# A change to a kernel

A Trainium2 kernel in raw Bass. Each change is traced through the code before it is run; then its result is given, and at the end why.

## The inputs

From the reference program:

~~~python
D_MODEL = 1024
BATCH = 1
SEQ = 512
DEPTH = 1
DEC_BATCH = 1
DEC_SEQ = 1024
PAST_LEN = 128
ATT_HEADS = 4
ATT_QK_DIM = 64
ATT_V_DIM = 2 * ATT_QK_DIM
ATT_WIDTH = ATT_HEADS * ATT_V_DIM
Q_BLOCK = 128
HG_HEADS = 4
HG_K = 128
HG_V = 128
HG_WIDTH = HG_HEADS * HG_V
HG_CHUNK = 64
MIX_WIDTH = ATT_WIDTH + HG_WIDTH
IN_SPLITS = (ATT_HEADS * 2 * ATT_QK_DIM, ATT_HEADS * 2 * ATT_QK_DIM, ATT_WIDTH,
             HG_HEADS * HG_K, HG_HEADS * HG_K, HG_HEADS * HG_K, HG_WIDTH, HG_WIDTH)
IN_WIDTH = sum(IN_SPLITS)
N_EXPERTS = 16
EC_CAPACITY = 2
EXPERT_FF = 1024
EPS = 1e-6
kernel_name = 'hybrid_diffattn_hgrn2_ec_encoder'
_drawn_inputs = setup_inputs
def setup_inputs(seed: int = 0) -> dict:
    key = jax.random.key(seed)
    ks = jax.random.split(key, 20)
    nrm = jax.random.normal
    f32 = jnp.float32
    return {
        'x_prompt': nrm(ks[0], (BATCH, SEQ, D_MODEL), f32),
        'x_sample': nrm(ks[1], (DEC_BATCH, DEC_SEQ, D_MODEL), f32),
        'norm_mix_g': 1.0 + 0.02 * nrm(ks[2], (DEPTH, D_MODEL), f32),
        'w_in': nrm(ks[3], (DEPTH, D_MODEL, IN_WIDTH), f32) * D_MODEL ** -0.5,
        'lambda_q1': 0.1 * nrm(ks[4], (DEPTH, ATT_QK_DIM), f32),
        'lambda_k1': 0.1 * nrm(ks[5], (DEPTH, ATT_QK_DIM), f32),
        'lambda_q2': 0.1 * nrm(ks[6], (DEPTH, ATT_QK_DIM), f32),
        'lambda_k2': 0.1 * nrm(ks[7], (DEPTH, ATT_QK_DIM), f32),
        'diff_subln_g': 1.0 + 0.02 * nrm(ks[8], (DEPTH, ATT_V_DIM), f32),
        'hgrn_lb': 0.5 * nrm(ks[9], (DEPTH, 2, HG_HEADS * HG_K), f32),
        'hgrn_norm_g': 1.0 + 0.02 * nrm(ks[10], (DEPTH, HG_V), f32),
        'w_out': nrm(ks[11], (DEPTH, MIX_WIDTH, D_MODEL), f32) * MIX_WIDTH ** -0.5,
        'norm_ffn_g': 1.0 + 0.02 * nrm(ks[12], (DEPTH, D_MODEL), f32),
        'w_router': nrm(ks[13], (DEPTH, D_MODEL, N_EXPERTS), f32) * D_MODEL ** -0.5,
        'w_gate': nrm(ks[14], (DEPTH, N_EXPERTS, D_MODEL, EXPERT_FF), f32) * D_MODEL ** -0.5,
        'w_up': nrm(ks[15], (DEPTH, N_EXPERTS, D_MODEL, EXPERT_FF), f32) * D_MODEL ** -0.5,
        'w_down': nrm(ks[16], (DEPTH, N_EXPERTS, EXPERT_FF, D_MODEL), f32) * EXPERT_FF ** -0.5,
        'final_norm_g': 1.0 + 0.02 * nrm(ks[17], (D_MODEL,), f32),
    }
def setup_inputs(seed=0):
    import zlib
    import numpy as np
    out = dict(_drawn_inputs(seed))
    spreads = {}
    factors = {'lambda_k1': 3.092,
     'lambda_q2': 3.058,
     'diff_subln_g': 4.29,
     'hgrn_norm_g': 4.728,
     'norm_ffn_g': 4.133,
     'final_norm_g': 2.872}
    for name, (base, spread) in spreads.items():
        noise = np.random.default_rng([zlib.crc32(name.encode()), seed]).standard_normal(out[name].shape)
        drawn = base * np.exp(spread * noise) if base else spread * noise
        out[name] = __import__('jax').numpy.asarray(drawn.astype(out[name].dtype))
    for name, factor in factors.items():
        out[name] = (out[name] * factor).astype(out[name].dtype)
    return out
~~~

## The kernel

This version passes the check below. Parts that the changes do not touch are left out, as marked.

~~~python
from contextlib import ExitStack, contextmanager
from dataclasses import dataclass
import numpy as np
import concourse.bass as bass
from concourse import mybir
F32 = mybir.dt.float32
F32R = mybir.dt.float32r
I32 = mybir.dt.int32
U32 = mybir.dt.uint32
ALU = mybir.AluOpType
ACT = mybir.ActivationFunctionType
AX_X = mybir.AxisListType.X
P = 128
D = 1024
DT = D // P
BLK = 512
BC = BLK // P
HEADS = 4
QK = 64
T_SAMPLE, T_PROMPT = 1024, 512
N_TOK = T_SAMPLE + T_PROMPT
COL_AQ, COL_AK, COL_AV, COL_HQ, COL_HFF, COL_HFB, COL_HI, COL_HG = range(0, 8 * BLK, BLK)
HALF = DT // 2
CUTS = 2
EXPERTS = 16
# ... lines 26 to 32 left out
GROUPS = [(0, T_SAMPLE // 2), (96, T_SAMPLE // 2), (64, T_PROMPT)]
CHOICE_ROWS = 112
BIG = 3.0e38
def level_masks():
# ... lines 37 to 40 left out
    for k in range(1, 6):
        half = 1 << (k - 1)
        pair = (s // (2 * half) == t // (2 * half)) & (s // half != t // half)
# ... lines 44 to 52 left out
        self.sem, self.end = sem, 0
class Signal:
    def __init__(self, line, per, ahead=True, times=HEADS):
        self.sem, self.per = line.sem, per
        self.fresh = ahead and line.end == 0
        self.start = per if self.fresh else line.end
        line.end = self.start + times * per
    def at(self, i, k):
        return i * self.per + (self.start + k + 1)
    def last(self, i):
        return self.at(i, self.per - 1)
class Uses:
    def __init__(self, uses):
        self.uses = uses
    def before(self, i, name):
        n = [u[0] for u in self.uses].index(name)
        _, signal, k = self.uses[n - 1]
        return signal.sem, signal.at(i if n else i - 1, k)
@contextmanager
def semaphores(nc, prefix):
    made = {}
    def sem(name):
        if name not in made:
            made[name] = Line(nc.alloc_semaphore(f"{prefix}_{name}"))
        return made[name]
# ... lines 78 to 82 left out
        self.eng, self.cells, self.constant, self.count = eng, cells, constant[:, 0:1], 0
    def __call__(self, part=slice(None)):
# ... lines 85 to 87 left out
class Rounds:
    def __init__(self, sem, table, shares, index):
        self.sem, self.table, self.shares, self.index = sem, table, shares, index
        of = lambda first, last: slice(GROUPS[first][0], GROUPS[last][0] + EXPERTS)
# ... lines 92 to 101 left out
    def step(self, dve, n):
        rows, column, what = self.steps[n]
# ... lines 104 to 112 left out
            dve.match_replace(table, eight, table, -2.0).then_inc(self.sem, 1)
def start_signals(eng, signals):
    for s in signals:
        if s.fresh:
            eng.sem_inc(s.sem, s.start)
def build(nc, x_s, x_p, g_mix, w_in, lq1, lk1, lq2, lk2, subln, lb_cols, hg_norm, w_out, g_ffn,
# ... lines 119 to 124 stand in the diff
        banks = [psum[:, b * BLK:(b + 1) * BLK] for b in range(8)]
        ident = keep("ident", [P, P])
        aff = keep("aff", [CHOICE_ROWS, T_SAMPLE // 2])
        shares, index = keep("shares", [CHOICE_ROWS, P]), keep("index", [CHOICE_ROWS, P], U32)
# ... lines 129 to 135 stand in the diff
        finish(nc, g_final, minus_half, y_dram, out_p, out_s)
class Constants:
    def __init__(self, nc, ctx, sem, ident, minus_half, aff, shares, ins):
        keep = lambda name, shape: ctx.enter_context(nc.sbuf_tensor(name, shape, F32))
        self.ins, self.ident, self.minus_half, self.aff, self.shares = ins, ident, minus_half, aff, shares
        self.slope_cols = keep("slope_cols", [P, 2, HEADS])
# ... lines 142 to 149 left out
        self.ident_in, self.loaded, self.exps = plain("ident_in"), plain("loaded"), plain("const_exps")
        self.halved, self.filled, self.chain = plain("halved"), plain("filled"), plain("const_chain")
        self.FILLED, self.CHAINED = 2 * HEADS + 2, 9
    def load_ident(self, sp):
        sp.dma_start(self.ident[:], self.ins["ident"]).then_inc(self.ident_in, 16)
    def loads(self, sp):
        for n, name in enumerate(("lq1", "lk1", "lq2", "lk2")):
            sp.dma_start(self.lam_in[:, n, :], self.ins[name][0].partition_broadcast(P)).then_inc(self.loaded, 16)
        sp.dma_start(self.lb_raw[:], self.ins["lb_cols"]).then_inc(self.loaded, 16)
        sp.dma_start(self.att_g[:], self.ins["subln"].rearrange("o p -> p o")).then_inc(self.loaded, 16)
        sp.dma_start(self.hg_g[:], self.ins["hg_norm"].rearrange("o p -> p o")).then_inc(self.loaded, 16)
    def halves(self, pool):
        pool.memset(self.minus_half[:], -0.5).then_inc(self.halved, 1)
        pool.wait_ge(self.halved, 1)
    def gpsimd(self, pool):
        for h in range(HEADS):
            slope = 2.0 ** (-8.0 * (h + 1) / HEADS)
            pool.memset(self.slope_cols[:, 0, h:h + 1], QK ** -0.5 / slope).then_inc(self.filled, 1)
            pool.memset(self.slope_cols[:, 1, h:h + 1], -slope).then_inc(self.filled, 1)
        pool.memset(self.aff[:], -1.0).then_inc(self.filled, 1)
        pool.memset(self.shares[:], 0.0).then_inc(self.filled, 1)
    def scalar(self, act):
        act.wait_ge(self.chain, 3)
        act.activation(self.lam_exp[:], self.lam_sum[:], ACT.Exp).then_inc(self.exps, 1)
        act.activation(self.lb_e[:], self.lb_r[:], ACT.Exp).then_inc(self.exps, 1)
        act.wait_ge(self.filled, self.FILLED)
    def tensor(self, pe):
        pass
    def vector(self, dve):
        chain, att_g, lb, lb_e, lb_r = self.chain, self.att_g, self.lb, self.lb_e, self.lb_r
        dve.wait_ge(self.loaded, 7 * 16)
        for n in range(2):
            dve.tensor_tensor_reduce(out=self.lam_prod[:, n, :], in0=self.lam_in[:, 2 * n, :],
                                     in1=self.lam_in[:, 2 * n + 1, :], scale=1.0, scalar=0.0,
                                     op0=ALU.mult, op1=ALU.add,
                                     accum_out=self.lam_sum[:, n:n + 1]).then_inc(chain, 1)
        dve.tensor_tensor(lb_r[:], self.lb_raw[:], self.lb_raw[:], ALU.subtract).then_inc(chain, 1)
        dve.wait_ge(self.exps, 2)
        dve.scalar_tensor_tensor(self.neg_lam[:], self.lam_exp[:, 1:2], -LAM_INIT, self.lam_exp[:, 0:1],
                                 ALU.add, ALU.subtract).then_inc(chain, 1)
        dve.reciprocal(lb_r[:], lb_e[:]).then_inc(chain, 1)
        dve.tensor_scalar(att_g[:], att_g[:], 1.0 - LAM_INIT, None, ALU.mult).then_inc(chain, 1)
        dve.wait_ge(chain, 5)
        dve.tensor_tensor(lb_e[:], lb_e[:], lb_r[:], ALU.mult).then_inc(chain, 1)
        dve.wait_ge(chain, 7)
        dve.tensor_tensor(lb[:], lb_e[:], lb_e[:], ALU.subtract).then_inc(chain, 1)
        dve.wait_ge(chain, 8)
        dve.tensor_scalar(self.one_minus_lb[:], lb[:], -1.0, 1.0, ALU.mult, ALU.add).then_inc(chain, 1)
        dve.wait_ge(chain, self.CHAINED)
        dve.wait_ge(self.filled, self.FILLED)
# ... lines 200 to 202 left out
class Heads:
    proj: object
    stages: tuple
    loads: object
    tensor: object
    scalar: object
    vector: object
    gpsimd: object
    signals: dict
def overlay(nc, ctx, size, layouts):
# ... lines 213 to 216 left out
    ctx.enter_context(nc.sbuf_tensor(f"held_{next(iter(layouts[0]))}", [P, size // 4], F32))
    return made
def mixer_memory(nc, ctx):
    sb = lambda name, shape, dt=F32: ctx.enter_context(nc.sbuf_tensor(name, shape, dt))
    s, p, o = Memory(), Memory(), Memory()
    T, TP, KB = T_SAMPLE, T_PROMPT, 1024
# ... lines 223 to 226 left out
    fend = [sb(f"fend_{d}", [P, T // P]) for d in "fb"]
    table = sb("table", [P, 2 * T - P])
    land = sb("land", [P, 3, T])
    low_raw = sb("w_raw", [P, 3, HALF, P])
    o.router = sb("router", [P, DT, EXPERTS])
    s.mixT = sb("mixT", [P, 2 * HEADS, T])
    for m in (s, p):
        m.v, m.k_rows, m.normed, m.squares, m.w_hi, m.w_lo, m.small, m.small_n = v, k_rows, normed, squares, w_hi, w_lo, small, small_n
        m.fend, m.dist = fend, table
        m.masks = table[:, 0:12 * 32].rearrange("p (k t) -> p k t", t=32)
        m.masked = table[:, 12 * 32:36 * 32].rearrange("p (n k t) -> p n k t", n=2, t=32)
        m.diag = table[:, 36 * 32:40 * 32].rearrange("p (n t) -> p n t", t=32)
# ... lines 239 to 251 stand in the diff
        {"mixT_p": ([P, 2 * HEADS, TP], F32), **{f"{name}{d}_p": ([P, TP], F32) for name in ("q", "k", "f1", "state") for d in range(2)}},
        {"mixT_held": ([P, 2 * HEADS, TP], F32), "h2_0": ([P, D], F32), "h2_1": ([P, D], F32), "h2T": ([P, DT, P], F32), "junk_o": ([P, D], F32)}))
    for m, of, end in ((s, of_s, ""), (p, of_p, "_p")):
        m.q, m.k, m.f1 = ([of[f"{name}{d}{end}"] for d in range(2)] for name in ("q", "k", "f1"))
        m.state = [of[f"state{d}{end}"][:].rearrange("p (n c) -> p n c", c=P) for d in range(2)]
    m_state = of_s
    p.mixT = of_p["mixT_p"]
    o.h2, o.h2T, o.junk = [of_o["h2_0"], of_o["h2_1"]], of_o["h2T"], of_o["junk_o"]
    of_h, of_a, of_p, of_o = overlay(nc, ctx, 24 * KB, (
        {"land3": ([P, T], F32), "land4": ([P, T], F32), "w_raw_s": ([P, 2, HALF, P], F32), "gate": ([P, T], F32),
         "at": ([P, T // P, P], F32), "fup": ([P, 2, BLK], F32)},
        {f"{name}{n}": ([P, T], F32R) for name in ("q_hi", "q_lo", "k_both") for n in range(2)},
        {"gate_p": ([P, TP], F32), "at_p": ([P, TP // P, P], F32), "fup_p": ([P, 2, BLK], F32),
         **{f"{name}{n}_p": ([P, TP], F32R) for name in ("q_hi", "q_lo", "k_both") for n in range(2)}},
        {"x1_0": ([P, D], F32), "x1_1": ([P, D], F32), "xr_0": ([P, D], F32), "xr_1": ([P, D], F32), "g_row_o": ([P, D], F32)}))
    s.land = [land[:, n, :] for n in range(3)] + [of_h["land3"], of_h["land4"]]
    p.land = [land[:, n // 2, n % 2 * TP:(n % 2 + 1) * TP] for n in range(5)]
    s.w_raw = [low_raw[:, n, :, :] for n in range(3)] + [of_h["w_raw_s"][:, n, :, :] for n in range(2)]
    for m, of, end in ((s, of_h, ""), (p, of_p, "_p")):
        m.gate, m.at = of[f"gate{end}"], of[f"at{end}"]
        m.fup = [of[f"fup{end}"][:, d, :] for d in range(2)]
    for m, of, end in ((s, of_a, ""), (p, of_p, "_p")):
        m.q_hi, m.q_lo, m.k_both = ([of[f"{name}{n}{end}"] for n in range(2)] for name in ("q_hi", "q_lo", "k_both"))
# ... lines 275 to 289 stand in the diff
    H = len(mem.h)
# ... lines 291 to 298 stand in the diff
    def tensor(pe):
        def body(step):
            kind, t = step
            if kind == "turn":
                if g == 0 and t == 0:
                    pe.wait_ge(consts.ident_in, 16)
# ... lines 305 to 313 stand in the diff
                    mm.then_inc(turned.sem, 1)
        return body
    def scalar(act):
        def body(step):
            kind, t = step
            if kind == "square":
                act.wait_ge(x_in[t].sem, x_in[t].last(0))
# ... lines 321 to 326 stand in the diff
                    act.copy(mem.hT_hi[:, 4 * b:4 * b + 4, t * P:(t + 1) * P], chunked(bank(t, b))).then_inc(hi_done.sem, 1)
        return body
    def vector(dve):
        def body(step):
            kind, t = step
            if kind == "square":
                dve.wait_ge(squared.sem, squared.at(0, t))
                dve.tensor_scalar(ms[:, t:t + 1], ss[:, t:t + 1], 1.0 / D, EPS, ALU.mult, ALU.add).then_inc(summed.sem, 1)
            elif kind == "scale":
                if t == 0:
                    dve.wait_ge(g_in.sem, g_in.last(0))
                dve.wait_ge(powed.sem, powed.at(0, t))
                if t >= H:
# ... lines 340 to 346 stand in the diff
                    dve.tensor_tensor(mem.hT_lo[part], chunked(bank(t, b)), mem.hT_hi[part].bitcast(F32),
                                      ALU.subtract).then_inc(lo_done.sem, 1)
        return body
    def gpsimd(pool):
        def body(step):
            kind, t = step
            if kind == "square":
# ... lines 354 to 360 stand in the diff
        self.w = w_in.rearrange("(n p) c -> p n c", p=P)
        self.NB = T // BLK
        self.units = 2 * len(cols)
        self.by_dve = by_dve
        self.raw_in = [Signal(sem(f"w_in{s}"), 16 * (self.units // ring)) for s in range(ring)]
        self.hi = Signal(sem("w_hi"), self.units)
        self.lo = Signal(sem("w_lo"), self.units)
        self.summed = Signal(sem("summed"), self.units * self.NB)
        self.land_act = Signal(sem("land_act"), len(cols) * self.NB)
# ... lines 370 to 383 left out
    def load(self, sp, j, column, u):
        part = self.w[:, (u % 2) * HALF:(u % 2 + 1) * HALF, self.cols[u // 2]:self.cols[u // 2] + BLK]
        src = part[:, :, 0:P] if column is None else part[:, :, P:][:, :, bass.ds(column, P)]
        if self.before and column is None and u < self.ring:
            if u < self.before.ring:
                last = self.before.units - self.before.ring + u
                sp.wait_ge(self.before.lo.sem, self.before.lo.at(HEADS - 1, last))
            else:
                sp.wait_ge(self.before.summed.sem, self.before.summed.last(HEADS - 1))
        sp.wait_ge(self.lo.sem, self.lo.at(j, u - self.ring))
        sp.dma_start(self.mem.w_raw[u % self.ring], src).then_inc(self.raw_in[u % self.ring].sem, 16)
    def split_hi(self, act, j, u, first):
        if self.before and first and u < 2:
            last = self.before.units - 2 + u
            act.wait_ge(self.before.summed.sem, self.before.summed.at(HEADS - 1, self.before.NB * (last + 1) - 1))
        arrived = self.raw_in[u % self.ring]
        act.wait_ge(arrived.sem, arrived.at(j, 16 * (u // self.ring) + 15))
        act.wait_ge(self.summed.sem, self.summed.at(j, self.NB * (u - 1) - 1))
        act.copy(self.mem.w_hi[:, u % 2, :, :], self.mem.w_raw[u % self.ring]).then_inc(self.hi.sem, 1)
    def split_lo(self, dve, j, u):
        dve.wait_ge(self.hi.sem, self.hi.at(j, u))
        dve.tensor_tensor(self.mem.w_lo[:, u % 2, :, :], self.mem.w_raw[u % self.ring],
                          self.mem.w_hi[:, u % 2, :, :].bitcast(F32), ALU.subtract).then_inc(self.lo.sem, 1)
    def multiply(self, pe, j, u, b, part, first):
        tile, half = divmod(u, 2)
        mem = self.mem
# ... lines 410 to 412 left out
        if half == 0 and part == 0:
            bank = self.bank_of(tile, b)
            if self.before and first and self.uses[bank].uses[0][0] == (tile, b):
                pe.wait_ge(*self.before.uses[bank].before(HEADS, self.before.uses[bank].uses[0][0]))
            if self.rows and first and u == 0 and b == 0:
                pe.wait_ge(self.rows.sem, self.rows.last(0))
            pe.wait_ge(*self.uses[bank].before(j, (tile, b)))
# ... lines 420 to 425 left out
        if part == CUTS - 1:
            mm.then_inc(self.summed.sem, 1)
    def piece(self, n):
        u, b, part = n // (CUTS * self.NB), n // CUTS % self.NB, n % CUTS
# ... lines 430 to 435 left out
def beside(slots, proj, lead=0):
# ... lines 437 to 440 left out
    for step in slots:
# ... lines 442 to 450 left out
    for step in slots:
# ... lines 452 to 457 left out
def spread(host, filler, counted):
    total = sum(map(counted, host))
    out, done, passed = [], 0, 0
    for step in host:
        out.append(step)
        passed += counted(step)
        upto = len(filler) * passed // total
        out += filler[done:upto]
        done = upto
    return out
def turning(NT, pairs):
    out = [("square", 0), ("square", 1)]
    for t in range(NT + pairs - 1):
        if t + 2 < NT:
            out.append(("square", t + 2))
        if t < NT:
            out += [("scale", t), ("turn", t)]
        if t >= pairs - 1:
# ... lines 476 to 493 stand in the diff
    into_attention = lambda step: step[0] == "h" and step[1][0] not in ("squares", "mean")
    joined = []
    for h, a in ((h_s, a_s), (h_p, a_p)):
        pieces = [("a", step) for step in a.stages[0] if step != ("take",)]
# ... lines 498 to 511 stand in the diff
                    body(step, i, i + 1)
# ... lines 513 to 520 stand in the diff
                if kind == "h":
                    h[g](step, HEADS - 1, None)
                else:
                    a[g](step, None, 0)
            heads(a[g], ats.stages[1])
            if g == 0:
# ... lines 527 to 534 stand in the diff
            if kind == "a":
                a[1](step, HEADS - 1, None)
            else:
                tile(step)
        for step in o_tiles:
            tile(step)
    with nc.Block() as block:
        @block.sync
        def _(sp):
            load, load_g = n_s.loads
            load(sp, 0)
            load(sp, 1)
            consts.load_ident(sp)
            load_g(sp)
# ... lines 549 to 580 stand in the diff
    NT, NB = T // P, T // BLK
    ident, lb, one_minus_lb, hg_g, carried, minus_half = (
        consts.ident, consts.lb, consts.one_minus_lb, consts.hg_g, consts.carried, consts.minus_half)
    X, FAR, TURN = banks[0:4], banks[4], banks[5]
    V, Q, FF_, FB, G = range(5)
    proj = Projection(sem, T, [COL_HI, COL_HQ, COL_HFF, COL_HFB, COL_HG], 5, [Q, G], banks[6:8], w_in, mem,
                      after and after.proj, rows.signals["lo_done"])
# ... lines 588 to 623 left out
    stages = beside([("none",)], proj), beside(slots, proj, NB), slots
# ... lines 625 to 630 left out
        for step in slots:
# ... lines 632 to 649 left out
    chunked = lambda bank: bank[:].rearrange("p (n c) -> p n c", c=P)
    def halves(tile, b, half):
        return tile[:, b * BLK:(b + 1) * BLK].rearrange("p (n a l) -> p n a l", a=2, l=half)
    def products(d, b, k):
        if k == 0:
            return mem.f1[d][:, b * BLK:(b + 1) * BLK]
        if k == 7:
            return mem.fend[d][:, b * BC:(b + 1) * BC]
        at = BLK - (BLK >> (k - 1))
        return mem.fup[d][:, at:at + (BLK >> k)]
# ... lines 660 to 668 stand in the diff
        sp.dma_start(mem.masks[:], masks_in).then_inc(mask_in, 16)
        with sp.Fori(0, HEADS - 1) as i:
            column = sp.snap(i * P)
            for u in range(proj.units):
                proj.load(sp, i + 1, column, u)
    def tensor(pe):
        start_signals(pe, [proj.summed, v_turned, *level_read, k_turned, added, o_summed, o_turned])
        def body(step, i, j):
# ... lines 677 to 681 left out
            elif kind == "v_rows":
                b = step[1]
                pe.wait_ge(proj.land_act.sem, proj.land_act.at(i, NB * V + b))
# ... lines 685 to 721 left out
            elif kind == "k_rows":
                d, b = step[1:]
                bank, uses = X[kt_bank(d, b)], x_uses[kt_bank(d, b)]
# ... lines 725 to 730 left out
            elif kind == "state":
                d, b = step[1:]
                bank, uses = X[ds_bank(d, b)], x_uses[ds_bank(d, b)]
# ... lines 734 to 768 left out
    def scalar(act):
        start_signals(act, [proj.hi, proj.land_act, q_taken, v_rows, far_placed, k_rows, squared])
        taken = {V: v_turned, Q: q_taken, FF_: gates, FB: gates, G: gate_taken}
        def body(step, i, j):
# ... lines 773 to 785 left out
            elif kind == "start":
# ... lines 787 to 789 left out
                for d in range(2):
                    act.copy(mem.q[d][:, 0:T], mem.land[Q][:, 0:T]).then_inc(q_taken.sem, 1)
            elif kind == "v_rows":
# ... lines 793 to 795 left out
                act.copy(mem.v[:, b * BC:(b + 1) * BC, :], chunked(TURN)).then_inc(v_rows.sem, 1)
            elif kind == "diag":
# ... lines 798 to 807 left out
                act.copy(at[64:128, :, 0:64], far[64:128, :, 32:96]).then_inc(far_placed.sem, 1)
            elif kind == "k_rows":
# ... lines 810 to 812 left out
                act.copy(mem.k_rows[:, b * BC:(b + 1) * BC, :], chunked(X[kt_bank(d, b)])).then_inc(k_rows.sem, 1)
# ... lines 814 to 823 left out
    def vector(dve):
        start_signals(dve, [proj.lo, proj.land_dve, gates, *updated, masked, summed_up, *state, mean,
                            normed, mixed])
        def level(d, b, k, i):
# ... lines 828 to 831 left out
            half = 1 << (k - 1)
# ... lines 833 to 835 left out
            late, early = (1, 0) if d == 0 else (0, 1)
# ... lines 837 to 839 left out
            dve.tensor_tensor(kk[:, :, early, :], kk[:, :, early, :],
                              f[:, :, late:late + 1].to_broadcast([P, n, half]),
                              ALU.mult).then_inc(updated[d].sem, 1)
        def body(step, i, j):
            kind = step[0]
            if kind == "split":
                proj.split_lo(dve, j, step[1])
            elif kind == "land" and step[1] in (Q, G):
                n = step[1]
                for b in range(NB):
                    dve.wait_ge(proj.land_act.sem, proj.land_act.at(j, NB * n + b))
                    part = mem.land[n][:, b * BLK:(b + 1) * BLK]
                    dve.tensor_tensor(part, proj.banks[proj.bank_of(n, b)][:], part,
# ... lines 853 to 858 stand in the diff
                    dve.wait_ge(k_made.sem, k_made.last(i - 1))
                    dve.tensor_scalar(mem.f1[d][:, 0:T], mem.land[n][:, 0:T],
                                      one_minus_lb[:, bass.ds(i + d * HEADS, 1)],
                                      lb[:, bass.ds(i + d * HEADS, 1)], ALU.mult,
                                      ALU.add).then_inc(gates.sem, 1)
# ... lines 864 to 957 left out
    signals = {"v_turned": v_turned, "q_taken": q_taken, "gates": gates, "gate_taken": gate_taken, "squared": squared,
               "mixed": mixed, "o_summed": o_summed, "summed_up": summed_up, "placed": placed}
    return Heads(proj, stages, loads, tensor, scalar, vector, gpsimd, signals)
def attention(sem, g, T, w_in, dist_in, consts, banks, mem, before):
    plain, sem = sem, lambda name: plain(f"a_{name}")
    NT, NB = T // P, T // BLK
    ident, slope_cols, neg_lam, att_g, carried, minus_half = (
# ... lines 965 to 967 left out
    proj = Projection(sem, T, [COL_AQ, COL_AK, COL_AV], 3, [], banks[6:8], w_in, mem, before.proj)
# ... lines 969 to 972 left out
    summed = Signal(sem("o_summed"), NT)
# ... lines 974 to 989 left out
    last = proj.units * NB
# ... lines 991 to 1020 left out
    stages = first, beside_at(slots, proj), alone
# ... lines 1022 to 1024 left out
    for step in slots:
# ... lines 1026 to 1032 left out
    chunked = lambda bank: bank[:].rearrange("p (n c) -> p n c", c=P)
# ... lines 1034 to 1044 left out
    def loads(sp):
        start_signals(sp, proj.raw_in)
        for u in range(proj.units):
            proj.load(sp, 0, None, u)
        for held in (before.signals["summed_up"], before.signals["placed"]):
            sp.wait_ge(held.sem, held.last(HEADS - 1))
        sp.dma_start(mem.dist[:], dist_in).then_inc(dist_ready, 16)
        with sp.Fori(0, HEADS - 1) as i:
            column = sp.snap(i * P)
            for u in range(proj.units):
                proj.load(sp, i + 1, column, u)
# ... lines 1056 to 1104 left out
    def scalar(act):
        start_signals(act, [proj.hi, proj.land_act, k_first, q_first, v_rows, exped, w_rows, squared])
        def body(step, i, j):
# ... lines 1108 to 1110 left out
            elif kind == "land":
# ... lines 1112 to 1119 left out
                for b in range(NB):
                    act.wait_ge(proj.summed.sem, proj.summed.at(j, (2 * n + 1) * NB + b))
                    to, of = mem.land[n][:, b * BLK:(b + 1) * BLK], proj.banks[proj.bank_of(n, b)]
# ... lines 1123 to 1162 left out
    def vector(dve):
        carry = Carrier(dve, carried[0], minus_half)
        start_signals(dve, [proj.lo, slopes, taken, biased, ratio, weighed, scales, rescaled, normed, mixed])
        def body(step, i, j):
# ... lines 1167 to 1188 left out
            elif kind == "scores":
# ... lines 1190 to 1194 left out
                psum = mem.pairs[m][:, 0:T] if NB == 2 else score_banks(t, m)[0][:]
# ... lines 1196 to 1242 left out
    def gpsimd(pool):
        start_signals(pool, [powed])
        def body(step, i, j):
            kind = step[0]
            if kind == "mean":
                b = step[1]
                pool.wait_ge(scales.sem, scales.at(i, 4 * b + 3))
                pool.wait_ge(normed.sem, normed.at(i, b - 1))
                pool.tensor_tensor(rstd[:, 0:BC], ms[:, 8:8 + BC], minus_half[:, 0:BC], ALU.pow).then_inc(powed.sem, 1)
        return body
# ... lines 1253 to 1255 left out
def project_out(sem, xs, w_out, g_ffn, w_router, consts, banks, mem, aff, shares, index, h2_dram, y_dram, before):
    NT = N_TOK // P
    ident, minus_half = consts.ident, consts.minus_half
    plain = lambda name: sem(f"o_{name}").sem
    RAW = len(mem.raw)
    w_in = [plain(f"w_in{s}") for s in range(RAW)]
    x_in = [plain(f"x_in{s}") for s in range(2)]
    g_in, r_in = plain("g_in"), plain("r_in")
# ... lines 1264 to 1267 left out
    turned, h_turned, logits = plain("turned"), plain("h_turned"), plain("logits")
# ... lines 1269 to 1274 left out
    chunked = lambda bank: bank[:].rearrange("p (n c) -> p n c", c=P)
# ... lines 1276 to 1278 left out
        group, at = divmod(t, BC)
# ... lines 1280 to 1282 left out
    tiles = []
    for t in range(NT + 1):
        if t + 1 < NT:
            tiles.append(("split", 2 * t + 2))
# ... lines 1287 to 1293 left out
            tiles.append(("rows", t))
        if t + 1 < NT:
            tiles.append(("split", 2 * t + 3))
# ... lines 1297 to 1310 left out
    def loads(sp):
# ... lines 1312 to 1336 left out
    def tensor(pe):
        def body(step):
            kind, t = step[0:2]
            if kind == "sum":
                half = step[2]
# ... lines 1342 to 1388 left out
    def scalar(act):
        def body(step):
            kind, t = step[0:2]
            if kind == "split":
# ... lines 1393 to 1397 left out
                tile, half = divmod(u, 2)
# ... lines 1399 to 1426 left out
    def gpsimd(pool):
        def body(step):
            kind, t = step[0:2]
            if kind == "norm":
                pool.wait_ge(mean, t + 1)
                pool.tensor_tensor(rstd[:, t:t + 1], ms[:, t:t + 1], minus_half[:, 0:1], ALU.pow).then_inc(powed, 1)
        return body
    def vector(dve):
        def body(step):
            kind, t = step[0:2]
            if kind == "split":
                u = t
                dve.wait_ge(m_hi, u + 1)
                tile, half = divmod(u, 2)
# ... lines 1441 to 1447 left out
            elif kind == "rows":
# ... lines 1449 to 1453 left out
                for h in range(2):
                    part = slice(h * BLK, (h + 1) * BLK)
# ... lines 1456 to 1484 left out
def choose(nc, ctx, ident, banks, shares, index):
    index_cols = ctx.enter_context(nc.sbuf_tensor("index_cols", [P, 2, EXPERTS], I32))
    gate_cols = ctx.enter_context(nc.sbuf_tensor("gate_cols", [P, 2, EXPERTS], F32))
    with ExitStack() as c:
        sem = c.enter_context(semaphores(nc, "c"))
        sb = lambda name, shape, dt=F32: c.enter_context(nc.sbuf_tensor(name, shape, dt))
# ... lines 1491 to 1493 left out
        filled, turned_back, found, turned, taken = (sem(s).sem for s in ("filled", "turned_back", "found", "turned", "taken"))
        one, two, three = (slice(first, first + EXPERTS) for first, _ in GROUPS)
        eights = lambda t: t.rearrange("p (n e) -> p n e", e=TOP)
        with nc.Block() as block:
            @block.gpsimd
            def _(pool):
                pool.memset(index_f[:], 0.0).then_inc(filled, 1)
            @block.scalar
            def _(act):
# ... lines 1503 to 1505 left out
            def _(dve):
# ... lines 1507 to 1529 left out
            def _(pe):
# ... lines 1531 to 1534 left out
def experts(nc, ctx, w_gate, w_up, w_down, ident, minus_half, psum, banks, index_cols, gate_cols, h2_dram, y_dram):
    RAW, PARTS, PAIRS, UNITS = 8, 4, EXPERTS // 2, 3 * DT
    Q = DT // 2
    with ExitStack() as c:
        sem = c.enter_context(semaphores(nc, "e"))
        sb = lambda name, shape, dt=F32: c.enter_context(nc.sbuf_tensor(name, shape, dt))
# ... lines 1541 to 1561 left out
        turned = Signal(sem("turned"), 2 * 4)
# ... lines 1563 to 1572 left out
        def half(p, stage):
# ... lines 1574 to 1581 left out
        def pair_steps(i, last):
# ... lines 1583 to 1585 left out
            for p in range(2):
                for n in range(UNITS):
                    ahead = n + PARTS - 1
# ... lines 1589 to 1616 left out
        with nc.Block() as block:
            @block.sync
            def _(sp):
                start_signals(sp, raw_in)
                def loads(i):
                    for p in range(2):
                        e = sp.snap(2 * i + p)
                        for n in range(UNITS):
                            sp.wait_ge(lo.sem, lo.at(i, p * UNITS + n - RAW))
                            s = n % RAW
                            if n < 4 * Q:
                                w, h = (w_gate, w_up)[n // Q % 2], n // (2 * Q)
                                at = (n % Q) * 2 * P
                                src = w[0, bass.ds(e, 1), at:at + 2 * P, h * BLK:(h + 1) * BLK].rearrange("e (a p) f -> p (e a) f", p=P)
                                to = raw[:, s, :].rearrange("p (a f) -> p a f", f=BLK)
                            else:
                                at = (n - 4 * Q) * P
                                src, to = w_down[0, bass.ds(e, 1), at:at + P, :].rearrange("e p f -> p e f"), raw[:, s:s + 1, :]
                            sp.dma_start(to, src).then_inc(raw_in[s].sem, 16)
# ... lines 1636 to 1638 left out
            def _(pe):
# ... lines 1640 to 1694 left out
            def _(act):
                start_signals(act, [hi, x_hi_made, gate_first, up_first, silued, hid_hi_made, scaled_low, scaled_s])
                def body(kind, i, p, n=None):
# ... lines 1698 to 1721 left out
                    elif kind == "silu":
                        for e in (4 * p + 2 * n, 4 * p + 2 * n + 1):
                            act.wait_ge(gate_sum.sem, gate_sum.at(i, e))
                            part = silu[:, 2 * (e % 4):2 * (e % 4) + 2, :]
                            act.activation(part, part, ACT.Silu).then_inc(silued.sem, 1)
                    elif kind == "high":
                        act.wait_ge(used.sem, used.at(i, p * UNITS - 1))
                        for e in (4 * p + 2 * n, 4 * p + 2 * n + 1):
                            part = (slice(None), slice(2 * (e % 4), 2 * (e % 4) + 2), slice(None))
# ... lines 1731 to 1746 left out
            def _(dve):
                start_signals(dve, [lo, x_lo_made, gate_sum, up_sum, product, hid_lo_made, scaled_p])
                def body(kind, i, p, n=None):
# ... lines 1750 to 1753 left out
                    elif kind == "turn":
                        for b, bank in enumerate(half((p - 1) % 2, "turn")):
                            dve.wait_ge(x_hi_made.sem, x_hi_made.at(i, 4 * p + b))
                            tiles = slice(2 * b, 2 * b + 2)
# ... lines 1758 to 1836 left out
def finish(nc, g_final, minus_half, y_dram, out_p, out_s):
    NT = N_TOK // P
    SLOTS_Y = 4
    with ExitStack() as c:
        lines = c.enter_context(semaphores(nc, "f"))
        sem = lambda name: lines(name).sem
        sb = lambda name, shape: c.enter_context(nc.sbuf_tensor(name, shape, F32))
        y, out, junk, g_row = sb("y", [P, SLOTS_Y, D]), sb("out", [P, SLOTS_Y, D]), sb("junk", [P, D]), sb("g_row", [P, D])
        ss, ms, rstd = sb("ss", [P, NT]), sb("ms", [P, NT]), sb("rstd", [P, NT])
        y_in, y_out = [sem(f"y_in{s}") for s in range(SLOTS_Y)], [sem(f"y_out{s}") for s in range(SLOTS_Y)]
        g_in, squared, mean, powed, normed = sem("g_in"), sem("squared"), sem("mean"), sem("powed"), sem("normed")
# ... lines 1848 to 1911 left out
~~~

## The check

Each version is built for the chip and then run in the instruction-level simulator with its race detector on. The run must end, and the outputs must be finite and agree with the reference within bounds. A version can fail by a data race, a semaphore race, a deadlock, NaN or inf, wrong values, a read of memory that it has not written, or a refusal by the build. The simulator fills memory that was never written with NaN and refuses most reads of bytes that still belong to an earlier tile. The race detector takes semaphore waits and drains, with what follows from them, as order. Queue order serves between TensorE's matmuls and transposes, except in the row-tile case below; on another engine it does not order a compute instruction's write after an earlier compute instruction's read, whatever the distance. It also counts as data races, when nothing orders them, two engines on one PSUM bank and 32-partition quadrant, reads included; two matmuls from different row tiles of one tiling mode into one bank and quadrant; and two Pool instructions in which different Q7 cores both read or both write the same 16 partitions, the cores being counted from each operand's start partition. A wait on an engine's compute instruction covers its earlier compute instructions. Most reads of SBUF or PSUM bytes last written under another tensor's name are refused, padding included.

## Change 1, to the kernel above

~~~diff
--- before.py
+++ after.py
@@ -119,6 +119,7 @@
           w_router, w_gate, w_up, w_down, g_final, masks_in, dist_in, ident_in, out_p, out_s):
     h2_dram = nc.dram_tensor("h2_rows", (N_TOK, D), F32, kind="Internal").ap()
     y_dram = nc.dram_tensor("y_rows", (N_TOK, D), F32, kind="Internal").ap()
+    turned_dram = nc.dram_tensor("turned_rows", (D, T_PROMPT), F32, kind="Internal").ap()
     with ExitStack() as whole:
         keep = lambda name, shape, dt=F32: whole.enter_context(nc.sbuf_tensor(name, shape, dt))
         psum = whole.enter_context(nc.psum_tensor("psum", [P, 8 * BLK], F32))
@@ -129,7 +130,7 @@
         minus_half = keep("minus_half", [P, BC])
         with ExitStack() as mixer:
             mix(nc, mixer, x_s, x_p, g_mix, w_in, lq1, lk1, lq2, lk2, subln, lb_cols, hg_norm, w_out, g_ffn, w_router,
-                masks_in, dist_in, ident_in, ident, minus_half, psum, banks, aff, shares, index, h2_dram, y_dram)
+                masks_in, dist_in, ident_in, ident, minus_half, psum, banks, aff, shares, index, h2_dram, y_dram, turned_dram)
         with ExitStack() as ffn:
             index_cols, gate_cols = choose(nc, ffn, ident, banks, shares, index)
             experts(nc, ffn, w_gate, w_up, w_down, ident, minus_half, psum, banks, index_cols, gate_cols, h2_dram, y_dram)
@@ -239,13 +240,12 @@
     o.w_hi, o.w_lo, o.small = w_hi, w_lo, small_o
     of_s, of_p, of_o = overlay(nc, ctx, 64 * KB, (
         {"hT_hi": ([P, DT, T], F32R), "hT_lo": ([P, DT, T], F32R)},
-        {"hP_hi": ([P, DT, TP], F32R), "hP_lo": ([P, DT, TP], F32R), "x_rows_p": ([P, 4, T], F32), "h_row_p": ([P, T], F32),
-         "g_row_p": ([P, T], F32), "junk_p": ([P, T], F32), "w_raw_p": ([P, 2, HALF, P], F32)},
+        {"hP_hi": ([P, DT, TP], F32R), "hP_lo": ([P, DT, TP], F32R), "hP_raw": ([P, DT, TP], F32), "w_raw_p": ([P, 2, HALF, P], F32)},
         {"wo_hi": ([P, DT, D], F32R), "wo_lo": ([P, DT, D], F32R)}))
     s.hT_hi, s.hT_lo = of_s["hT_hi"], of_s["hT_lo"]
     p.hT_hi, p.hT_lo = of_p["hP_hi"], of_p["hP_lo"]
     o.wo_hi, o.wo_lo = of_o["wo_hi"], of_o["wo_lo"]
-    p.xt, p.h, p.g_row, p.junk = [of_p["x_rows_p"][:, n, :] for n in range(4)], [of_p["h_row_p"]], of_p["g_row_p"], of_p["junk_p"]
+    p.hT_raw = of_p["hP_raw"]
     p.w_raw = [low_raw[:, n, :, :] for n in range(3)] + [of_p["w_raw_p"][:, n, :, :] for n in range(2)]
     of_s, of_p, of_o = overlay(nc, ctx, 32 * KB, (
         {f"{name}{d}": ([P, T], F32) for name in ("q", "k", "f1", "state") for d in range(2)},
@@ -275,15 +275,19 @@
     s.xt = [land[:, n, :] for n in range(3)] + [of_h["land3"], s.q[0], s.q[1], s.k[0], s.k[1]]
     s.h = [s.f1[0], s.f1[1]]
     s.g_row, s.junk = (m_state[f"state{d}"] for d in range(2))
+    spare = [s.mixT[:, n, :] for n in range(2 * HEADS)]
+    p.xt, p.h, p.g_row, p.junk = spare[0:4], spare[4:6], s.g_row, s.junk
+    p.turned = [tile.rearrange("p (n c) -> p n c", c=P) for tile in spare[6:8]]
     o.raw = [land[:, n, :] for n in range(3)]
     o.x1, o.xr, o.g_row = [of_o["x1_0"], of_o["x1_1"]], [of_o["xr_0"], of_o["xr_1"]], of_o["g_row_o"]
     o.mixT = [s.mixT[:, :, t * P:(t + 1) * P] for t in range(T // P)] + [p.mixT[:, :, t * P:(t + 1) * P] for t in range(TP // P)]
     return s, p, o
-def normalise(sem, g, T, x, g_mix, consts, tiles, mem, before):
+def normalise(sem, g, T, x, g_mix, consts, tiles, mem, before=None, turned_dram=None):
     NT = T // P
     signal = lambda name, per: Signal(sem(f"n_{name}"), per, ahead=False, times=1)
     x_in = [signal(f"x_in{t}", 16) for t in range(NT)]
-    g_in = signal("g_in", 16)
+    g_in = before.signals["g_in"] if before else signal("g_in", 16)
+    stored = [sem(f"n_stored{s}").sem for s in range(2)]
     squared, powed, scaled, summed = (signal(name, NT) for name in ("squared", "powed", "scaled", "summed"))
     turned, hi_done, lo_done = (signal(name, 2 * NT) for name in ("turned", "hi_done", "lo_done"))
     ss, ms, rstd = (mem.small_n[:, n, :] for n in range(3))
@@ -291,8 +295,6 @@
     bank = lambda t, b: tiles[t % len(tiles)][b]
     chunked = lambda bank: bank[:].rearrange("p (n c) -> p n c", c=P)
     def load(sp, t):
-        if before and t == 0:
-            sp.wait_ge(before.proj.summed.sem, before.proj.summed.last(HEADS - 1))
         sp.dma_start(mem.xt[t][:], x[t * P:(t + 1) * P, :]).then_inc(x_in[t].sem, 16)
     def load_g(sp):
         sp.dma_start(mem.g_row[:], g_mix[0].partition_broadcast(P)).then_inc(g_in.sem, 16)
@@ -305,9 +307,10 @@
                 pe.wait_ge(scaled.sem, scaled.at(0, t))
                 for b in range(2):
                     if t >= len(tiles):
-                        pe.wait_ge(lo_done.sem, lo_done.at(0, 2 * (t - len(tiles)) + b))
+                        read = hi_done if before else lo_done
+                        pe.wait_ge(read.sem, read.at(0, 2 * (t - len(tiles)) + b))
                     elif before:
-                        pe.wait_ge(before.proj.land_act.sem, before.proj.land_act.last(HEADS - 1))
+                        pe.wait_ge(before.signals["lo_done"].sem, before.signals["lo_done"].last(0))
                     for n in range(4):
                         mm = pe.transpose(bank(t, b)[:, n * P:(n + 1) * P],
                                           mem.h[t % H][:, (4 * b + n) * P:(4 * b + n + 1) * P], consts.ident[:])
@@ -321,6 +324,15 @@
                 if t:
                     act.wait_ge(squared.sem, squared.at(0, t - 1))
                 act.activation(mem.junk[:], mem.xt[t][:], ACT.Square, accum_out=ss[:, t:t + 1]).then_inc(squared.sem, 1)
+            elif kind == "split" and before:
+                if t >= 2:
+                    act.wait_ge(stored[t % 2], 16 * (t // 2))
+                for b in range(2):
+                    act.wait_ge(turned.sem, turned.at(0, 2 * t + b))
+                    act.copy(mem.turned[t % 2][:, 4 * b:4 * b + 4, :], chunked(bank(t, b))).then_inc(hi_done.sem, 1)
+                act.wait_ge(hi_done.sem, hi_done.at(0, 2 * t + 1))
+                act.dma_start(turned_dram.rearrange("(n p) c -> p n c", p=P)[:, :, t * P:(t + 1) * P],
+                              mem.turned[t % 2]).then_inc(stored[t % 2], 16)
             elif kind == "split":
                 for b in range(2):
                     act.wait_ge(turned.sem, turned.at(0, 2 * t + b))
@@ -340,7 +352,7 @@
                     dve.wait_ge(turned.sem, turned.at(0, 2 * (t - H) + 1))
                 dve.scalar_tensor_tensor(mem.h[t % H][:], mem.xt[t][:], rstd[:, t:t + 1], mem.g_row[:],
                                          ALU.mult, ALU.mult).then_inc(scaled.sem, 1)
-            elif kind == "split":
+            elif kind == "split" and not before:
                 for b in range(2):
                     dve.wait_ge(hi_done.sem, hi_done.at(0, 2 * t + b))
                     part = (slice(None), slice(4 * b, 4 * b + 4), slice(t * P, (t + 1) * P))
@@ -354,7 +366,32 @@
                 pool.wait_ge(summed.sem, summed.at(0, t))
                 pool.tensor_tensor(rstd[:, t:t + 1], ms[:, t:t + 1], consts.minus_half[:, 0:1], ALU.pow).then_inc(powed.sem, 1)
         return body
-    return Heads(None, (), (load, load_g), tensor, scalar, vector, gpsimd, {"lo_done": lo_done})
+    return Heads(None, (), (load, load_g), tensor, scalar, vector, gpsimd, {"lo_done": lo_done, "g_in": g_in, "stored": stored})
+def unpack(sem, turned_dram, mem, before):
+    QUARTERS = DT // 2
+    loaded = [sem(f"u_loaded{q}").sem for q in range(QUARTERS)]
+    hi_done, lo_done = (Signal(sem(f"u_{name}"), QUARTERS, ahead=False, times=1) for name in ("hi_done", "lo_done"))
+    of = lambda tile, q: tile[:, 2 * q:2 * q + 2, :]
+    def loads(sp):
+        sp.wait_ge(before.proj.summed.sem, before.proj.summed.last(HEADS - 1))
+        for q in range(QUARTERS):
+            sp.dma_start(of(mem.hT_raw, q), of(turned_dram.rearrange("(n p) c -> p n c", p=P), q)).then_inc(loaded[q], 16)
+    def scalar(act):
+        def body(step):
+            q = step[1]
+            act.wait_ge(loaded[q], 16)
+            act.copy(of(mem.hT_hi, q), of(mem.hT_raw, q)).then_inc(hi_done.sem, 1)
+        return body
+    def vector(dve):
+        def body(step):
+            q = step[1]
+            dve.wait_ge(hi_done.sem, hi_done.at(0, q))
+            dve.tensor_tensor(of(mem.hT_lo, q), of(mem.hT_raw, q), of(mem.hT_hi, q).bitcast(F32),
+                              ALU.subtract).then_inc(lo_done.sem, 1)
+        return body
+    nothing = lambda eng: lambda step: None
+    return Heads(None, ([("unpack", q) for q in range(QUARTERS)],), loads, nothing, scalar, vector, nothing,
+                 {"lo_done": lo_done})
 class Projection:
     def __init__(self, sem, T, cols, ring, by_dve, banks, w_in, mem, before=None, rows=None):
         self.cols, self.ring, self.mem, self.banks, self.before, self.rows = cols, ring, mem, banks, before, rows
@@ -476,18 +513,19 @@
             out.append(("split", t - pairs + 1))
     return out
 def mix(nc, ctx, x_s, x_p, g_mix, w_in, lq1, lk1, lq2, lk2, subln, lb_cols, hg_norm, w_out, g_ffn, w_router,
-        masks_in, dist_in, ident_in, ident, minus_half, psum, banks, aff, shares, index, h2_dram, y_dram):
+        masks_in, dist_in, ident_in, ident, minus_half, psum, banks, aff, shares, index, h2_dram, y_dram, turned_dram):
     sem = ctx.enter_context(semaphores(nc, "m"))
     consts = Constants(nc, ctx, sem, ident, minus_half, aff, shares,
                        {"ident": ident_in, "lq1": lq1, "lk1": lk1, "lq2": lq2, "lk2": lk2, "lb_cols": lb_cols,
                         "subln": subln, "hg_norm": hg_norm})
     mem_s, mem_p, mem_o = mixer_memory(nc, ctx)
     mem_s.pairs = [psum[:, 0:2 * BLK], psum[:, 2 * BLK:4 * BLK]]
-    n_s = normalise(sem, 0, T_SAMPLE, x_s, g_mix, consts, (banks[0:2], banks[2:4]), mem_s, None)
+    n_s = normalise(sem, 0, T_SAMPLE, x_s, g_mix, consts, (banks[0:2], banks[2:4]), mem_s)
+    n_p = normalise(sem, 1, T_PROMPT, x_p, g_mix, consts, (banks[0:2], banks[2:4]), mem_p, n_s, turned_dram)
     h_s = hgrn(sem, 0, T_SAMPLE, w_in, masks_in, consts, banks, mem_s, None, n_s)
     a_s = attention(sem, 0, T_SAMPLE, w_in, dist_in, consts, banks, mem_s, h_s)
-    n_p = normalise(sem, 1, T_PROMPT, x_p, g_mix, consts, (banks[6:8],), mem_p, a_s)
-    h_p = hgrn(sem, 1, T_PROMPT, w_in, masks_in, consts, banks, mem_p, a_s, n_p)
+    u_p = unpack(sem, turned_dram, mem_p, a_s)
+    h_p = hgrn(sem, 1, T_PROMPT, w_in, masks_in, consts, banks, mem_p, a_s, u_p)
     a_p = attention(sem, 1, T_PROMPT, w_in, dist_in, consts, banks, mem_p, h_p)
     o = project_out(sem, (x_s, x_p), w_out, g_ffn, w_router, consts, banks, mem_o, aff, shares, index, h2_dram, y_dram, a_p)
     o_weights, o_tiles = o.stages
@@ -498,14 +536,18 @@
         held = 1 + 3 * a.proj.NB
         joined.append(spread([("h", step) for step in h.stages[2]], pieces[:-held], into_attention)
                       + [("a", ("take",))] + pieces[-held:])
-    half = 1 + a_s.stages[2].index(("weigh", T_SAMPLE // P // 2 - 2))
-    early, late = ([("a", step) for step in part] for part in (a_s.stages[2][:half], a_s.stages[2][half:]))
     any_of_a = lambda step: step[0] == "a"
-    crossing = (spread(early, [("n", step) for step in turning(T_PROMPT // P, 1)], any_of_a)
+    split_at = 1 + a_s.stages[2].index(("weigh", 0))
+    early, late = ([("a", step) for step in part] for part in (a_s.stages[2][:split_at], a_s.stages[2][split_at:]))
+    crossing = (early + [("u", step) for step in u_p.stages[0]]
                 + spread(late, [("h", step) for step in h_p.stages[0]], any_of_a))
+    begun = 2 * CUTS * h_s.proj.NB
+    opening = ([("h", step) for step in h_s.stages[0][:begun]]
+               + spread([("h", step) for step in h_s.stages[0][begun:]],
+                        [("n", step) for step in turning(T_PROMPT // P, 2)], lambda step: True))
     ending = spread([("a", step) for step in a_p.stages[2]], [("o", step) for step in o_weights], any_of_a)
     def program(eng, bodies, tile, made):
-        n, h, a = bodies
+        n, h, a, (unpacked,) = bodies
         def heads(body, steps):
             with eng.Fori(0, HEADS - 1) as i:
                 for step in steps:
@@ -513,8 +555,11 @@
         for step in turning(T_SAMPLE // P, 2):
             n[0](step)
         made(eng)
-        for step in h_s.stages[0]:
-            h[0](step, None, 0)
+        for kind, step in opening:
+            if kind == "h":
+                h[0](step, None, 0)
+            else:
+                n[1](step)
         for g, (hs, ats) in enumerate(((h_s, a_s), (h_p, a_p))):
             heads(h[g], hs.stages[1])
             for kind, step in joined[g]:
@@ -527,8 +572,8 @@
                 for kind, step in crossing:
                     if kind == "a":
                         a[0](step, HEADS - 1, None)
-                    elif kind == "n":
-                        n[1](step)
+                    elif kind == "u":
+                        unpacked(step)
                     else:
                         h[1](step, None, 0)
         for kind, step in ending:
@@ -549,32 +594,29 @@
             for t in range(2, T_SAMPLE // P):
                 load(sp, t)
             consts.loads(sp)
-            h_s.loads(sp)
+            load, _ = n_p.loads
+            h_s.loads(sp, lambda: [load(sp, t) for t in range(T_PROMPT // P)])
             a_s.loads(sp)
-            load, load_g = n_p.loads
-            for t in range(T_PROMPT // P):
-                load(sp, t)
-                if t == 0:
-                    load_g(sp)
+            u_p.loads(sp)
             h_p.loads(sp)
             a_p.loads(sp)
             o.loads(sp)
         @block.tensor
         def _(pe):
-            program(pe, [[k.tensor(pe) for k in pair] for pair in ((n_s, n_p), (h_s, h_p), (a_s, a_p))],
+            program(pe, [[k.tensor(pe) for k in pair] for pair in ((n_s, n_p), (h_s, h_p), (a_s, a_p), (u_p,))],
                     o.tensor(pe), consts.tensor)
         @block.scalar
         def _(act):
-            program(act, [[k.scalar(act) for k in pair] for pair in ((n_s, n_p), (h_s, h_p), (a_s, a_p))],
+            program(act, [[k.scalar(act) for k in pair] for pair in ((n_s, n_p), (h_s, h_p), (a_s, a_p), (u_p,))],
                     o.scalar(act), consts.scalar)
         @block.vector
         def _(dve):
-            program(dve, [[k.vector(dve) for k in pair] for pair in ((n_s, n_p), (h_s, h_p), (a_s, a_p))],
+            program(dve, [[k.vector(dve) for k in pair] for pair in ((n_s, n_p), (h_s, h_p), (a_s, a_p), (u_p,))],
                     o.vector(dve), consts.vector)
         @block.gpsimd
         def _(pool):
             consts.halves(pool)
-            program(pool, [[k.gpsimd(pool) for k in pair] for pair in ((n_s, n_p), (h_s, h_p), (a_s, a_p))],
+            program(pool, [[k.gpsimd(pool) for k in pair] for pair in ((n_s, n_p), (h_s, h_p), (a_s, a_p), (u_p,))],
                     o.gpsimd(pool), consts.gpsimd)
 def hgrn(sem, g, T, w_in, masks_in, consts, banks, mem, after, rows):
     plain, sem = sem, lambda name: plain(f"h_{name}")
@@ -660,9 +702,11 @@
     def all_mixed(eng):
         if after:
             eng.wait_ge(after.signals["mixed"].sem, after.signals["mixed"].last(HEADS - 1))
-    def loads(sp):
+    def loads(sp, behind_ring=None):
         start_signals(sp, proj.raw_in)
         for u in range(proj.units):
+            if u == proj.ring and behind_ring:
+                behind_ring()
             proj.load(sp, 0, None, u)
         if after:
             sp.wait_ge(after.signals["biased"].sem, after.signals["biased"].last(HEADS - 1))
@@ -853,6 +897,9 @@
                                       ALU.mult).then_inc(proj.land_dve.sem, 1)
             elif kind == "start":
                 all_mixed(dve)
+                if g == 0:
+                    for stored in rows.signals["stored"]:
+                        dve.wait_ge(stored, 16 * (T_PROMPT // P) // 2)
                 dve.wait_ge(mask_in, 16 * (g + 1))
                 for d, n in enumerate((FF_, FB)):
                     dve.wait_ge(proj.land_act.sem, proj.land_act.at(i, NB * n + NB - 1))
~~~

### Trace

1. The diff in order.
- `build`: new DRAM scratch `turned_rows` (1024 x 512 F32), passed to `mix`.
- `mixer_memory`: the 64 KiB overlay for the prompt loses the row, g, junk and h tiles and gains `hP_raw` (16 KiB). `p.xt`, `p.h` and `p.turned` become rows of `s.mixT`. `p.g_row` and `p.junk` become `s.g_row` and `s.junk`.
- `normalise`: `before=None`; prompt `g_in` reused; new semaphores `n_stored0/1`; the SP wait at the prompt's first `load` is removed; PE waits on `hi_done` for a bank's reuse; ACT copies to `mem.turned` and stores to DRAM; DVE does nothing for the prompt split.
- `unpack`: new, loads `turned_dram` in four quarters, splits into `hT_hi` and `hT_lo`, semaphores `u_*`.
- `mix`: `n_p` is built right after `n_s` on banks 0 to 3; `u_p` supplies rows for `h_p`; new list `opening`, and `crossing` is redefined.
- SP program: prompt x loads are issued inside `h_s.loads`, at `u == proj.ring`.
- `hgrn`: `loads` gets `behind_ring`; DVE `start` for g == 0 waits on both `stored` semaphores.

2. Overlay space. `hP_hi` 16 KiB, `hP_lo` 16, `hP_raw` 16, `w_raw_p` 2 x 4 x 128 x 4 = 4 KiB: 52 of 64 KiB. It fits.

3. Shapes of the borrowed rows. `s.mixT[:, n, :]` is [128, 1024] F32, D = 1024. Eight rows serve as 4 xt, 2 h and 2 turned. `H = len(mem.h)` = 2. `p.turned` is [128, 8, 128], and the DRAM view `(n p) c -> p n c` cut at `t * P` is [128, 8, 128]. The shapes agree. ACT may issue a plain DMA, as the Trainium skill's page on DMA says for HWDGE.

4. Are the small columns shared safely? `m.small_n` is one tensor for both batches, so prompt t = 0 rewrites `ss`, `ms`, `rstd` column 0. ACT has waited `turned` for sample tile 7, which follows `scaled` 7, `powed` 7, `summed` 7 and `squared` 7. That orders its new `ss` writes after the DVE reads, and its new `junk` writes after its own sample squares. DVE has waited `powed` 7 before rewriting `ms`; Pool waits the prompt's `summed`, which covers earlier DVE scales that read `rstd`. Closed.

5. PSUM banks. Prompt transposes use banks 0 to 3, the sample projection uses 6 and 7. For t = 0 and 1 PE waits the sample `lo_done` last, value 16, so all sample reads of these banks are over. For t = 2 it waits prompt `hi_done` at 2 * 0 + b, the only reader. No conflict. The later uses of banks 0 to 3 by `hgrn` lie partly in omitted lines; DVE's `start` wait on `stored` comes after those ACT reads.

6. The stores. `stored[0]` receives t = 0 and 2, `stored[1]` t = 1 and 3, each 32 in all. ACT at t = 2 and 3 waits 16 * 1 before rewriting the row. ACT waits `hi_done` at 2t + 1 before the DMA. DVE at `start` waits 16 * 4 // 2 = 32. Both counts are complete, and only one DMA is in flight per semaphore. This wait also covers the reads of `g_row`, xt and h, and the writes of `junk`, before the state and mixT tiles are written. Closed.

7. `unpack`. SP waits `a_s.proj.summed` last, so the sample hT tiles are no longer read by PE. Each quarter has its own `u_loaded` semaphore, waited at 16 once. The DRAM rows were stored before DVE's `start`, on which the projection of the sample attention depends. `u_lo_done` counts 4, and `h_p`'s first multiply waits `rows.last(0)` = 4. Closed.

8. Prompt loads against the removed wait. The removed lines were `if before and t == 0: sp.wait_ge(before.proj.summed.sem, ...)`. The names of the load semaphores are `Signal(sem(f"n_{name}"), ...)` with `x_in{t}`: no `g` in them, and `sem` returns the cached Line (`if name not in made`). So `n_x_in0` to `n_x_in3` serve both batches. Sample: start 0, `last(0)` = 16. Prompt: start 16, `last(0)` = 32. Does anything on SP now hold the prompt load until the sample's wait for 16 is over?

9. SP's stream by hand. Sample loads 0 and 1, ident, g, loads 2 to 7, then seven constant loads, none with a wait. Then `h_s.loads`: `start_signals(sp, proj.raw_in)` and u = 0 to 4. `self.before` is None for `h_s`, because `after` is None, so only `sp.wait_ge(self.lo.sem, self.lo.at(j, u - self.ring))` remains. The units are 10, ring 5, `lo.start` = 10; `at(0, -5)` = 10 - 5 + 1 = 6, and u = 4 gives `at(0, -1)` = 10.

10. Who brings `lo` to 10? `start_signals(dve, [proj.lo, ...])` inside `hgrn.vector`, and `k.vector(dve)` is evaluated as an argument before `program` emits any step. DVE therefore gives the 10 before it waits for anything of the sample normalisation. The five SP waits show nothing about ACT. At u = 5, `if u == proj.ring and behind_ring: behind_ring()` runs before `proj.load` for u = 5, whose `lo.at(0, 0)` = 11 would be the first real wait. The four prompt loads are issued ahead of it.

11. The consequence. `load(sp, 0)` for the sample and for the prompt can both be in flight, both with `.then_inc(x_in[0].sem, 16)`. ACT at sample `square` 0 waits `x_in[0]` >= 16. Up to 32 increments may come, and no edge places the prompt's after ACT's wait. The Trainium skill's DMA page warns that two DMAs in flight on one semaphore let the later one's engine completions fill the count, and that completion is not FIFO per issuing engine. The same applies to `x_in[1]` to `x_in[3]`.

12. Is it perhaps only a data question? The destinations differ: the sample goes to `land`, the prompt to `mixT` rows, so the writes do not collide. The wait, however, can be met by different increments, and the sample tile could be read before it has landed. It is met at the start of the kernel, before any other changed region.

13. Deadlock in `opening`? PE, ACT, DVE and Pool walk one list. `begun` = 2 * 2 * 2 = 8 leading steps, and `spread` places all prompt steps by the end. The prompt loads need no one, and the u = 5 load waits only on `lo`, which does not need SP's later instructions. No cycle appears in the printed lines.

14. Weighing. Space, banks, store counts, small columns and unpacking close. The fault is the lost ordering between sample and prompt loads on the shared `n_x_in0..3` semaphores: the order graph lacks the edge on every schedule, so the detector should report it even where the DMAs happen to finish in order. The forecast is a semaphore race at the sample's first `x_in` waits.

Verdict before the run: it fails with a semaphore race (chance of passing: 7 in 100).

### Result

The version failed with a semaphore race.

~~~text
SemaphoreRace: SP (I-84) increments semaphore 106:m_n_x_in0 from 16 to 32 and is not ordered after Activation (I-5861)'s wait for it >= 16, which can be met by SP (I-52) (incremented it to 16) and also by this update: on hardware the wait may pass after either.
~~~

## Trying a fix

Step 11 found this fault: I-52 is the sample load on `n_x_in0`, I-84 the prompt load, and I-5861 ACT's wait for 16. Each prompt load must come after ACT has passed that tile's sample wait. The sample's `squared` count for the tile proves it.

~~~diff
--- before.py
+++ after.py
@@ -296,4 +296,6 @@
     chunked = lambda bank: bank[:].rearrange("p (n c) -> p n c", c=P)
     def load(sp, t):
+        if before:
+            sp.wait_ge(before.signals["squared"].sem, before.signals["squared"].at(0, t))
         sp.dma_start(mem.xt[t][:], x[t * P:(t + 1) * P, :]).then_inc(x_in[t].sem, 16)
     def load_g(sp):
@@ -367,5 +369,6 @@
                 pool.tensor_tensor(rstd[:, t:t + 1], ms[:, t:t + 1], consts.minus_half[:, 0:1], ALU.pow).then_inc(powed.sem, 1)
         return body
-    return Heads(None, (), (load, load_g), tensor, scalar, vector, gpsimd, {"lo_done": lo_done, "g_in": g_in, "stored": stored})
+    return Heads(None, (), (load, load_g), tensor, scalar, vector, gpsimd,
+                 {"lo_done": lo_done, "g_in": g_in, "stored": stored, "squared": squared})
 def unpack(sem, turned_dram, mem, before):
     QUARTERS = DT // 2
~~~

SP waits for sample `squared` counts 1 to 4 before prompt loads 0 to 3. ACT adds each count only after its `x_in[t]` wait, so all four semaphores gain the missing edge. The sample loads are already issued, so no cycle arises. Later `n_squared` increments follow the counted ones on ACT, and no semaphore or space is added. The main risk is a second fault in the borrowed `mixT` rows or in left-out lines. Chance of passing: 84 in 100.

The patched version passed the check.

The pass confirms that the four waits on `squared` order the shared `x_in` counts. They cure the fault; the borrowed `mixT` rows show no fault in the simulator, and the patched version was not run on a chip. The cause's "must come after" is too strong: a name with `g` in it would also do, and so would an order after the sample load's own 16 increments. The patch gives up some overlap: prompt loads 0 to 3 now wait for sample squares 0 to 3. The weight load at `u == 5` is held no further, since it already waited for `lo` 11, which comes from the first weight split, after all the sample squares on ACT.

## Why change 1 failed

The deciding rule is in the message and in how a wait for at least a count works: an increment that the wait did not count is safe when ordered after the wait or after the increments it counted. The prompt load had neither order. A chip could be harmed: the Trainium skill's DMA page reports stale partitions on trn2 from two DMAs sharing one semaphore.

The trace in hindsight. Steps 8 to 11 decided it and hold: the cached name without `g`, the thresholds 16 and 32, and SP waits that the 10 from DVE meets up front. The recount agrees: `at(0, -5)` = 6, `at(0, -1)` = 10, `at(0, 0)` = 11. Steps 5 and 13 lean in part on omitted lines, the later users of banks 0 to 3 and the body of `beside`. The pass of the patched version shows that the checker finds no fault there or in the store, unpack and space steps, in the simulator only.

To carry over. When a change removes a wait or issues a second batch's DMAs earlier, check whether their semaphores are cached by a name shared with the first batch, and whether anything still orders the new increments after the first batch's waits or after the increments that those waits count.
